# A change to a kernel

A Trainium2 kernel in raw Bass. Each change is traced through the code before it is run; then its result is given, and at the end why.

## The inputs

From the reference program:

~~~python
D_MODEL = 1024
BATCH = 1
SEQ = 256
DEPTH = 2
HEAD_DIM = 64
HEADS_PER_GROUP = 4
GROUP_WIDTH = HEADS_PER_GROUP * HEAD_DIM
N_MIXERS = 4
D_MIX = N_MIXERS * GROUP_WIDTH
MLA_Q_RANK = 192
MLA_KV_RANK = 128
MLA_NOPE_DIM = HEAD_DIM
MLA_ROPE_DIM = 32
MLA_V_DIM = HEAD_DIM
ROPE_THETA = 10000.0
Q_BLOCK = 128
MOBA_BLOCK = 256
MOBA_TOPK = 3
MOBA_Q_CHUNK = 32
CONV_WIDTH = 31
NUM_BUCKETS = 32
MAX_DISTANCE = 1024
NORM_EPS = 1e-6
COLS_MLA = MLA_Q_RANK + MLA_KV_RANK + MLA_ROPE_DIM
COLS_SB = 3 * GROUP_WIDTH
COLS_MOBA = 3 * GROUP_WIDTH
COLS_CONV = 2 * GROUP_WIDTH
COLS_GATE = D_MIX
D_IN_PROJ = COLS_MLA + COLS_SB + COLS_MOBA + COLS_CONV + COLS_GATE
SPLITS = [COLS_MLA, COLS_MLA + COLS_SB, COLS_MLA + COLS_SB + COLS_MOBA,
          COLS_MLA + COLS_SB + COLS_MOBA + COLS_CONV]
CHUNK = 64
N_MIXERS_2 = 2
GLA_HEADS = 4
GLA_DK = D_MODEL // 2
GLA_DV = D_MODEL
GLA_DK_HEAD = GLA_DK // GLA_HEADS
GLA_DV_HEAD = GLA_DV // GLA_HEADS
GLA_GATE_RANK = 16
MAX_REL = 128
def setup_inputs(seed=0):
    out = dict(first_inputs(seed))
    for name, value in second_inputs(seed + 1).items():
        if name != "x":
            out[name + "_2"] = value
    return out
def setup_inputs(seed=0):
    import zlib
    import numpy as np
    out = dict(_drawn_inputs(seed))
    spreads = {}
    factors = {'mla_q_norm_g': 5.222,
     'mla_kv_norm_g': 2.984,
     'conv_ln_b': 3.386,
     'gla_b_gk_2': 7.111,
     'gla_g_norm_2': 23.59,
     'att_b_in_2': 7.52,
     'att_rel_bias_2': 5.903}
    for name, (base, spread) in spreads.items():
        noise = np.random.default_rng([zlib.crc32(name.encode()), seed]).standard_normal(out[name].shape)
        drawn = base * np.exp(spread * noise) if base else spread * noise
        out[name] = __import__('jax').numpy.asarray(drawn.astype(out[name].dtype))
    for name, factor in factors.items():
        out[name] = (out[name] * factor).astype(out[name].dtype)
    return out
~~~

## The kernel

This version passes the check below. Parts that the changes do not touch are left out, as marked.

~~~python
from contextlib import ExitStack
import itertools
import math
import concourse.bass as bass
from concourse import mybir
import numpy as np
F32 = mybir.dt.float32
U32 = mybir.dt.uint32
I32 = mybir.dt.int32
ALU = mybir.AluOpType
ACT = mybir.ActivationFunctionType
P = 128
S = 256
# ... lines 14 to 58 left out
NCOLB = 168
# ... lines 60 to 80 left out
        self.sem, self.per = sem, per
# ... lines 82 to 85 left out
        self.eng, self.sem, self.n = eng, sem, 0
# ... lines 87 to 94 left out
def build(nc, x, units, cols, small, post_g, consts, onehot, rel_bias, crow_in, colb_in,
          ln_rows, low_in, gk_in, att_line, v_row, out):
    with ExitStack() as ctx:
        def sb(name, shape, dt=F32):
            return ctx.enter_context(nc.sbuf_tensor(name, shape, dt))
        def sem(name):
            return ctx.enter_context(nc.semaphore(name))
# ... lines 102 to 153 left out
        colb = sb("colb", [P, NCOLB])
# ... lines 155 to 212 left out
        shsc = view2(4 * KC)
        ucoef = view2(4, 2, KC)
        ytmp = view2(NT, D)
        stay = 3 * D + 2 * D + 4 * KC + 8 * KC + NT * D
        view3 = views(stay)
        low = view3(S)
        state = view3(3, H, S)
        la, las = (state[:, i].rearrange("p h s -> p (h s)").rearrange("p (t d) -> p t d", t=NT) for i in range(2))
        cum = state[:, 2]
        epos, eneg, eend = view3(H, S), view3(H, S), view3(H, S)
        qf, qb, kf, kb, ke = (view3(H, S) for _ in range(5))
        ken = view3(NT, H, P)
        vg = yT.rearrange("p k s -> p (k s)").rearrange("p (t d) -> p t d", t=NT)
        att = view3(H, NT, P)
        view4 = views(stay)
        hsum = view4(3, 4, P)
        relu = view4(2, S)
        hid = view4(3, 2, S)
        tline = view4(H, S)
        tcur = view4(H, S)
        vrow = view4(D)
        vcur = view4(GW)
        bcur = view4(4)
        tsum = view4(4, 4, P)
        prod = view4(7, P)
        csum = view4(7, P)
        qk4 = view4(2, 2, S)
        v4 = view4(NT, GW)
        dlast, slast = view4(D), view4(512)
        at_end, flat_tsum = arena[:, stay:stay + UNIT], tsum.rearrange("p i k n -> p (i k n)")
        gate_dram = nc.dram_tensor("gate_scratch", (2 * DEPTH, D), F32, kind="Internal").ap()
        rr_dram = nc.dram_tensor("rr_scratch", (H, 384), F32, kind="Internal").ap()
        landed = [sem(f"landed{i}") for i in range(SLOTS)]
        used = [sem(f"used{i}") for i in range(SLOTS)]
        x_in = [sem(f"x_in{t}") for t in range(NT)]
        ident_in, pre_in = sem("ident_in"), sem("pre_in")
        const_in, rel_in, relb_in, line_in, rr_out, y_out = (sem(n) for n in (
            "const_in", "rel_in", "relb_in", "line_in", "rr_out", "y_out"))
        layer_in, sm_in, gb_in = event("layer_in", 16), event("sm_in", 16), event("gb_in", 16)
        act_step, dve_step = sem("act_step"), sem("dve_step")
        ones_ready, rr_psum, rr_ready = sem("ones_ready"), sem("rr_psum"), sem("rr_ready")
        crow_landed, crow_tanh = sem("crow_landed"), sem("crow_tanh")
        x_new = event("x_new", 2)
        ss_ready = event("ss_ready", 2)
        ms_ready = event("ms_ready", 2)
        xs_ready = event("xs_ready", 4)
        htp_ready = event("htp_ready", 4)
        ht_act, ht_dve = event("ht_act", 3 * KC // 2), event("ht_dve", KC // 2)
        mu_ready = event("mu_ready", 2)
        ssm_ready = event("ssm_ready", 1)
        cn_ready = event("cn_ready", 4)
        cnp_ready = event("cnp_ready", 1)
        ct_ready = event("ct_ready", 3)
        th_ready = event("th_ready", 1)
        xg_ready = event("xg_ready", 1)
        gate_tanh, silu_ready = event("gate_tanh", 4), event("silu_ready", 4)
        up_ready = event("up_ready", 2)
        upc_ready = event("upc_ready", 6)
        qk_ready = event("qk_ready", 4)
        v_ready = event("v_ready", 2)
        z_ready = event("z_ready", 2)
        pad_ready = event("pad_ready", 3)
        spl_ready = event("spl_ready", 1)
        nl_ready = event("nl_ready", 3)
        sfx_ready = event("sfx_ready", 3)
        lbs_ready = event("lbs_ready", 3)
        ex_ready = event("ex_ready", 1)
        at_ready = event("at_ready", 2)
        rope_ready = event("rope_ready", 4)
        qkp_ready = event("qkp_ready", 4)
        qkT_ready = event("qkT_ready", 4)
        rinv_ready = event("rinv_ready", 8)
        score_ready, nm_ready, exp_ready, pn_ready = (event(n, 8) for n in (
            "score_ready", "nm_ready", "exp_ready", "pn_ready"))
        ptp_ready, pt_ready, pv_ready = (event(n, 8) for n in ("ptp_ready", "pt_ready", "pv_ready"))
        osb_ready = event("osb_ready", 1)
        y_ready = event("y_ready", 5)
        conv_ready = event("conv_ready", 2)
        cvp_ready = event("cvp_ready", 3)
        cnat_ready = event("cnat_ready", 2)
        z_conv = event("z_conv", 2)
        osq_ready, sso_ready = event("osq_ready", 4), event("sso_ready", 2)
        fixed_ready = sem("fixed_ready")
        colb_ready, gla_in, lnrow_in, line2_in = (sem(n) for n in ("colb_ready", "gla_in", "lnrow_in", "line2_in"))
        gcol_ready, gate_out, row_in = sem("gcol_ready"), sem("gate_out"), [sem(f"row_in{g}") for g in range(2 * DEPTH)]
        tb_ready = sem("tb_ready")
        modc_used, coef_ready = event("modc_used", 2), event("coef_ready", 2)
        tp_ready = event("tp_ready", 4)
        y_part = sem("y_part")
        var_ready, root_ready = event("var_ready", NT), event("root_ready", NT)
        us_act, us_dve = event("us_act", 3 * KC // 2), event("us_dve", KC // 2)
        xn_ready, xu_ready = event("xn_ready", 2), event("xu_ready", 1)
        lowp_ready, low_ready, lgp_ready, las_ready = (sem(n) for n in ("lowp_ready", "low_ready", "lgp_ready", "las_ready"))
        la_ready, cump_ready, cum_ready, decay_ready = (sem(n) for n in ("la_ready", "cump_ready", "cum_ready", "decay_ready"))
        qkm_ready, gate_ready = sem("qkm_ready"), sem("gate_ready")
        attp_ready, att_ready, kep_ready, ken_ready = (sem(n) for n in ("attp_ready", "att_ready", "kep_ready", "ken_ready"))
        stp_ready, st0_ready, st_ready = sem("stp_ready"), sem("st0_ready"), sem("st_ready")
        og_psum, og_sq, og_ready, ogp_ready, yg_ready = (sem(n) for n in (
            "og_psum", "og_sq", "og_ready", "ogp_ready", "yg_ready"))
        relu_ready, hid_ready = event("relu_ready", 5), event("hid_ready", SEVEN + 4)
        hsum_ready, wsum_ready, seven_ready = event("hsum_ready", SEVEN), event("wsum_ready", SEVEN), event("seven_ready", 1)
        up_half, prod_ready = event("up_half", SEVEN), event("prod_ready", 2 * SEVEN - 1)
        tsum_ready, usum_ready = event("tsum_ready", 3), event("usum_ready", SEVEN - 1)
        last_product = event("last_product", 6)
        last_up, bank_free = event("last_up", 3), event("bank_free", 1)
        GATE_ROW = {(0, 0): 0, (0, 1): 1, (1, 0): 0, (1, 1): 2}
        wsum = yT[:].rearrange("p a b -> p (a b)").rearrange("p (i n) -> p i n", i=4)
        wsum_last = gateT[:].rearrange("p a b -> p (a b)").rearrange("p (i n) -> p i n", i=4)
        usum = [b[:].rearrange("p a b -> p (a b)").rearrange("p (i k n) -> p i k n", i=4, k=4) for b in (ytmp, gateT)]
        SB = G + A[1:4]
        LAST_BANKS = (A[0], A[2], A[1], A[3])
        OUT_PARTS = ((0, slice(0, D)), (1, slice(0, 512)), (1, slice(512, D)))
        bc_ready, cur_ready = event("bc_ready", 1), event("cur_ready", 2)
        qa_ready, ka_ready = event("qa_ready", 2), event("ka_ready", 2)
        v4_ready, oq_ready = event("v4_ready", 2), event("oq_ready", 1)
        asum = [b.rearrange("p (i k n) -> p i k n", i=4, k=4) for b in (
            arena[:, stay:stay + UNIT], gateT[:].rearrange("p a b -> p (a b)"), ytmp[:].rearrange("p a b -> p (a b)"))]
        asum_ready, quad_tsum, quad_drained, pool_step = (sem(n) for n in ("asum_ready", "quad_tsum", "quad_drained", "pool_step"))
        QUAD_BANKS = ((G[0], G[1]), (G[2], G[0]), (G[1], G[2]))
        four = lambda b: b.rearrange("p (i k n) -> p i k n", i=4, k=4)
        flat = lambda b: b[:].rearrange("p a b -> p (a b)")
        mix_tsum = four(flat(xs))
        MIX_SUMS = [four(flat((ytmp, gateT)[u % 2])) for u in range(7)]
        MIX_SUMS.append(four(state[:, 0:2].rearrange("p i h s -> p (i h s)")))
        MIX_BANKS = ((G[2], G[3]), (A[2], A[3]), (G[2], G[3]), (A[2], A[3]), (A[0], A[1]), (A[2], A[3]),
                     (G[0], G[1]), (G[2], G[3]))
        MIX_OUT = [[ke[:, 2 * u + c].rearrange("p (t n) -> p t n", t=NT) for c in range(2)] for u in range(2)]
        MIX_OUT += [[vg[:, :, S * u + c * P:S * u + (c + 1) * P] for c in range(2)] for u in range(4)]
        MIX_OUT += [[gateT[:, 2 * u + c].rearrange("p (t n) -> p t n", t=NT) for c in range(2)] for u in range(2)]
        mix_tmp = [b[:, 0:384].rearrange("p (i n) -> p i n", i=3) for b in (
            ken.rearrange("p t h d -> p (t h d)"), cum.rearrange("p h s -> p (h s)"))]
        msum_ready, mtsum_ready, mix_drained = (sem(n) for n in ("msum_ready", "mtsum_ready", "mix_drained"))
        w_gated, sum_ready, dev_ready = (sem(n) for n in ("w_gated", "sum_ready", "dev_ready"))
        sx, nmean = sb("sx", [P, 2 * NT]), sb("nmean", [P, NT])
        dump = tsum.rearrange("p i k n -> p (i k n)")[:, 0:D]
        ow_ready, oi_ready, op_ready, ob_ready = (event(*e) for e in (
            ("ow_ready", 8), ("oi_ready", 2), ("op_ready", 7), ("ob_ready", 4)))
        TURN_BANKS = (G[0], G[1], A[2], G[2])
        OUT_UNITS = DEPTH * [(U_O0, U_O1, U_O2, U_O3)] + [tuple(N_GLA + GW_AT[12 + w] for w in range(4))]
        OUT_UNITS.append(tuple(N_ATT + 12 + w for w in range(4)))
        MIXER, HEADS = DEPTH, DEPTH + 1
        row = lambda b: b.rearrange("p h s -> p (h s)")
        two = lambda b: [b[:, i].rearrange("p (k n) -> p k n", k=2) for i in range(H)]
        OUT_W.append([[row(kf), row(kb), row(qb), row(ke)],
                      [row(eneg), row(eend), ken.rearrange("p t h d -> p (t h d)"), row(epos)]])
        OUT_D.append([two(att.rearrange("p h t q -> p h (t q)")), two(qf)])
        OUT_W.append([[ada[:], xs[:, 1, :], row(tline), crow[:]],
                      [at_end[:, 0:D], flat_tsum[:, 0:D], at_end[:, D:2 * D], flat_tsum[:, D:2 * D]]])
        OUT_D.append([[b[:, S * i:S * (i + 1)].rearrange("p (k n) -> p k n", k=2) for i in range(H)] for b in (dlast, vrow)])
        HEADS_S = [hid[:, i].rearrange("p c s -> p (c s)") for i in range(3)] + [slast]
        MIX_S = [state[:, i // 2, i % 2 * 2:i % 2 * 2 + 2].rearrange("p h s -> p (h s)") for i in range(4)]
        OUT_BANKS = DEPTH * [(A[3], G[0], G[1], A[1], A[2], A[0], G[2])] + [(A[0], G[0], G[2], G[1], A[1], A[3], A[2]),
                                                                        (G[0], G[1], A[0], G[3], A[1], G[2], A[2])]
        OUT_BLOCKS = ((0, 0), (0, 1), (1, 1), (1, 0))
        out_block = [gateT[:].rearrange("p a b -> p (a b)")[:, 512 * i:512 * (i + 1)] for i in range(4)]
        def tile_banks(s, t):
            return (G[3], G[1]) if (s, t) == (3, 1) else (G[t], G[2 + t])
        def wait_landed(eng, turns, n):
            eng.wait_ge(landed[n % SLOTS], 16 * (turns + n // SLOTS + 1))
        def wait_used(eng, turns, n):
            eng.wait_ge(used[n % SLOTS], turns + n // SLOTS + 1)
        N_UNITS = units.shape[0]
        block = ctx.enter_context(nc.Block())
        @block.sync
        def _(sp):
            sp.dma_start(xt[:, 0, :], x[0, 0:P, :]).then_inc(x_in[0], 16)
            sp.dma_start(ident, consts[:, K_ID:K_ID + P]).then_inc(ident_in, 16)
            for s in range(SLOTS):
                w = [t.rearrange("p (k n) -> p k n", k=4)[:, :, 0:MLA_IN if s <= U_MLA1 else 512] for t in (raw[:, s, :], units[s, :, :])]
                sp.dma_start(w[0], w[1]).then_inc(landed[s], 16)
                if s == U_MLA0:
                    sp.dma_start(xt[:, 1, :], x[0, P:S, :]).then_inc(x_in[1], 16)
                if s == U_MLA1:
                    sp.dma_start(oneh[:], onehot).then_inc(rel_in, 16)
                if s == 3:
                    sp.dma_start(kst[:, P:], consts[:, P:]).then_inc(const_in, 16)
            with sp.Fori(1, N_UNITS // SLOTS) as i:
                for s in range(SLOTS):
                    sp.wait_ge(used[s], i)
                    sp.dma_start(raw[:, s, :], units[i * SLOTS + s, :, :]).then_inc(landed[s], 16)
            for i, (t, c) in enumerate(OUT_PARTS):
                sp.wait_ge(xu_ready.sem, xu_ready.at(3, i + 1))
                sp.dma_start(out[0, t * P:(t + 1) * P, c], xt[:, t, c]).then_inc(y_out, 16)
            sp.wait_ge(y_out, 16 * len(OUT_PARTS))
        @block.gpsimd
        def _(pool):
            ch = Chain(pool, pool_step)
            pool.memset(zeros[:], 0.0).then_inc(fixed_ready, 1)
            pool.memset(eps[:], LN_EPS).then_inc(fixed_ready, 1)
            pool.memset(eps_x[:], EPS).then_inc(fixed_ready, 1)
            pool.memset(relb[:], 1.0).then_inc(ones_ready, 1)
            for l in range(DEPTH):
                pool.dma_start(pre[:, l, :], cols[l, :, C_PRE:C_PRE + KC]).then_inc(pre_in, 16)
            def layer_pads(l):
                for b in (qT, kT):
                    pool.memset(b[QD:P, :, :], 0.0).then_inc(pad_ready.sem, 1)
                pool.wait_ge(pad_ready.sem, pad_ready.at(l, 2))
                pool.memset(cT[QR - P:P, 1, :], 0.0).then_inc(pad_ready.sem, 1)
                pool.wait_ge(pad_ready.sem, pad_ready.at(l, 3))
            def layer_vectors(l):
                if l > 0:
                    pool.wait_ge(x_new.sem, x_new.at(l, 2))
                pool.dma_start(col[:], cols[l, :, :]).then_inc(layer_in.sem, 16)
                wait_used(pool, T1 * l, U_MLA1)
                if l == 0:
                    pool.dma_start(crow[:], crow_in.to_broadcast([P, D])).then_inc(crow_landed, 16)
                pool.dma_start(sm[:], small[l, :, :]).then_inc(sm_in.sem, 16)
                layer_pads(l)
                wait_used(pool, T1 * l, U_CA)
                pool.dma_start(gb[:], post_g[l, :, :].to_broadcast([P, D])).then_inc(gb_in.sem, 16)
            pool.wait_ge(ones_ready, 1)
            pool.dma_start(relb[0:NB, :], rel_bias).then_inc(relb_in, 16)
            pool.wait_ge(xs_ready.sem, xs_ready.at(0, 1))
            def store_gate(g):
                pool.wait_ge(gcol_ready, g + 1)
                pool.dma_start(gate_dram[g, :].rearrange("(p k) -> p k", p=P), gcol[:, g, :]).then_inc(gate_out, 16)
                pool.wait_ge(gate_out, 16 * (g + 1))
            def load_gate(g):
# ... lines 431 to 437 stand in the diff
            pool.dma_start(rr_dram, rr[:]).then_inc(rr_out, 16)
            pool.wait_ge(rr_out, 16)
            pool.dma_start(zline[:], bass.AP(rr_dram.tensor, 0, [[1, P], [384, H], [1, S]])).then_inc(line_in, 16)
            pool.wait_ge(line_in, 16)
            pool.tensor_copy(moba_bias[:], zline[:, :, ::-1]).then_inc(fixed_ready, 1)
            store_gate(0)
            for l in range(1, DEPTH):
                layer_vectors(l)
            store_gate(1)
            pool.wait_ge(x_new.sem, 2 * DEPTH + 2)
            for g in range(2):
                load_gate(g)
            pool.dma_start(ln_row[:].rearrange("p g d -> p (g d)"), ln_rows[0, :, :].to_broadcast([P, 2 * D])).then_inc(lnrow_in, 16)
            pool.memset(att[:], 0.0).then_inc(fixed_ready, 1)
            def norm_rows(s):
                pool.wait_ge(xu_ready.sem, xu_ready.at(s - 1, 1))
                pool.dma_start(ln_row[:].rearrange("p g d -> p (g d)"), ln_rows[s, :, :].to_broadcast([P, 2 * D])).then_inc(lnrow_in, 16)
            norm_rows(1)
            pool.wait_ge(xn_ready.sem, xn_ready.at(0, 2))
            pool.dma_start(vrow[:], v_row.to_broadcast([P, D])).then_inc(line2_in, 16)
            def quad_weights(u):
                n = N_ATT + 3 + u
                w = raw[:, n % SLOTS, :].rearrange("p (k n) -> p k n", k=KC)
                a = [[w[:, 4 * k:4 * k + 4, c * P:(c + 1) * P] for k in range(2)] for c in range(2)]
                d = asum[u % 3]
                wait_landed(pool, 0, n)
                if u >= 3:
                    wait_used(pool, 0, n - 3)
                ch.do(pool.tensor_tensor(d[:, 0], a[1][0], a[1][1], ALU.add))
                ch.do(pool.tensor_tensor(d[:, 2], a[0][0], a[1][0], ALU.subtract))
                ch.sync(1)
                ch.do(pool.tensor_tensor(d[:, 1], d[:, 0], a[0][0], ALU.subtract))
                ch.sync()
                pool.tensor_tensor(d[:, 3], a[0][1], d[:, 1], ALU.subtract).then_inc(asum_ready, 1)
            def head_lines(qd):
                pool.dma_start(tline[:], bass.AP(att_line.tensor, 384 * H * qd, [[1, P], [384, H], [1, S]])).then_inc(line2_in, 16)
            def projection_biases(qd):
                pool.tensor_copy(bcur[:], colb[:, B_QK + 4 * qd:B_QK + 4 * qd + 4]).then_inc(bc_ready.sem, 1)
            def head_biases(qd):
                pool.wait_ge(line2_in, 16 * (qd + 2))
                pool.tensor_copy(vcur[:], vrow[:, GW * qd:GW * (qd + 1)]).then_inc(cur_ready.sem, 1)
                pool.tensor_copy(tcur[:], tline[:, :, ::-1]).then_inc(tb_ready, 1)
                pool.wait_ge(tb_ready, qd + 1)
                pool.memset(tcur[0:CHUNK, :, S - CHUNK:], NEG).then_inc(cur_ready.sem, 1)
                if qd < H - 1:
                    head_lines(qd + 1)
            head_lines(0)
            projection_biases(0)
            head_biases(0)
            store_gate(2)
            load_gate(2)
            store_gate(3)
            load_gate(3)
            pool.wait_ge(xn_ready.sem, xn_ready.at(1, 2))
            quad_weights(0)
            pool.wait_ge(quad_tsum, 1)
            quad_weights(1)
            quad_weights(2)
            for qd in range(H - 1):
                pool.wait_ge(nm_ready.sem, HE + H * qd + 1)
                projection_biases(qd + 1)
                if qd < H - 2:
                    quad_weights(3 * qd + 3)
                pool.wait_ge(nm_ready.sem, HE + H * qd + H)
                head_biases(qd + 1)
                if qd < H - 2:
                    quad_weights(3 * qd + 4)
                    quad_weights(3 * qd + 5)
            norm_rows(2)
            norm_rows(3)
        @block.scalar
        def _(act):
            ch = Chain(act, act_step)
            def head_exp(h0, j):
                b = j % 2
                act.wait_ge(nm_ready.sem, h0 + j + 1)
                ch.do(act.activation(probs[:, b, 0:P], probs[:, b, 0:P], ACT.Exp, scale=-1.0,
                                     bias=nm[:, b, 0:1], accum_out=rsum[:, b, 0:1]))
                act.activation(probs[:, b, P:384], probs[:, b, P:384], ACT.Exp, scale=-1.0,
                               bias=nm[:, b, 1:2], accum_out=rsum[:, b, 1:2]).then_inc(exp_ready.sem, 1)
# ... lines 518 to 529 left out
            act.wait_ge(fixed_ready, 3)
# ... lines 531 to 788 left out
        def _(dve):
# ... lines 790 to 815 left out
            def gate_columns(g, n):
                wait_used(dve, 0, n)
                dve.wait_ge(colb_ready, 16)
                dve.scalar_tensor_tensor(gcol[:, g, :], gacc[:, g, :], 1.0, colb[:, B_GATE + KC * g:B_GATE + KC * (g + 1)],
# ... lines 820 to 872 left out
            def coefficients(s):
# ... lines 874 to 876 left out
                dve.wait_ge(colb_ready, 16)
                dve.tensor_tensor(shsc[:, c], acc[:, lay, c], colb[:, B_ADA + 32 * lay + 16 * i:B_ADA + 32 * lay + 16 * (i + 1)],
# ... lines 879 to 884 left out
                else:
                    g, b = (colb[:, c + 8 * (s - 1):c + 8 * s] for c in (B_LNG, B_LNB))
# ... lines 887 to 960 left out
            for l in range(DEPTH):
# ... lines 962 to 1049 left out
                dve.wait_ge(fixed_ready, 4)
# ... lines 1051 to 1498 left out
            dve.wait_ge(fixed_ready, 5)
# ... lines 1500 to 1534 left out
            for q in range(4):
# ... lines 1536 to 1540 left out
                for i in range(2):
                    c = 2 * q + i
                    dve.scalar_tensor_tensor(yT[:, c, :], TURN_BANKS[q][:, i * S:(i + 1) * S], colb[:, B_GN + c:B_GN + c + 1],
# ... lines 1544 to 1649 left out
        def _(pe):
# ... lines 1651 to 1731 left out
            pe.wait_ge(fixed_ready, 1)
# ... lines 1733 to 2352 left out
def lay_out(i):
# ... lines 2354 to 2408 left out
    colb = np.concatenate([columns(b_ada[:, [0, 1, 3, 4]].reshape(-1)), columns(ln_g[:3].reshape(-1)),
# ... lines 2410 to 2418 left out
    return {
# ... lines 2420 to 2422 left out
        "colb": colb, "ln_rows": np.stack([ln_g, ln_b], 1).reshape(4, 1, 2 * D),
# ... lines 2424 to 2436 left out
~~~

## The check

Each version is built for the chip and then run in the instruction-level simulator with its race detector on. The run must end, and the outputs must be finite and agree with the reference within bounds. A version can fail by a data race, a semaphore race, a deadlock, NaN or inf, wrong values, a read of memory that it has not written, or a refusal by the build. The simulator fills memory that was never written with NaN and refuses most reads of bytes that still belong to an earlier tile.

## Change 1, to the kernel above

~~~diff
--- before.py
+++ after.py
@@ -431,7 +431,8 @@
                 pool.dma_start(gate_row[:, GATE_ROW[g // 2, g % 2], :], gate_dram[g:g + 1, :].to_broadcast([P, D])).then_inc(
                     row_in[g], 16)
             layer_vectors(0)
-            pool.dma_start(colb[:], colb_in).then_inc(colb_ready, 16)
+            pool.memset(colb[:], 0.0).then_inc(fixed_ready, 1)
+            pool.dma_start(colb[:], colb_in, accum_op=ALU.add).then_inc(colb_ready, 16)
             pool.dma_start(wlow[:].rearrange("p k r -> p (k r)"), low_in).then_inc(gla_in, 16)
             pool.dma_start(wgk[:], gk_in).then_inc(gla_in, 16)
             pool.wait_ge(rr_ready, 1)
~~~

### Trace

1. The diff has one hunk, in the gpsimd block after `layer_vectors(0)`. It adds `pool.memset(colb[:], 0.0)` with +1 on `fixed_ready`. It also turns the plain load of `colb` ([P, 168] F32, SBUF) into an accumulating DMA, `accum_op=ALU.add`, still +16 on `colb_ready`. Buffer touched: `colb`. Semaphores: `fixed_ready` (one extra count) and `colb_ready` (total unchanged).

2. Legality. An accumulating DMA may be issued only from GpSimd, and this one is `pool.dma_start`. The source `colb_in` is loaded into an F32 tile and built from float columns, so no cast is visible. The memset writes SBUF from Pool, which is allowed. The destination is the full tile, each element named once. Nothing printed points to a build refusal, and no space is added.

3. Intended values. 0.0 + `colb_in` equals `colb_in`, and without the memset the accumulate would read unwritten bytes. The result is right only if the memset has landed before the DMA reads `colb`.

4. Does anything order the memset before the DMA? The two lines are adjacent on the Pool queue: `pool.memset(colb[:], 0.0).then_inc(fixed_ready, 1)` and then `pool.dma_start(colb[:], colb_in, accum_op=ALU.add)`. No `wait_ge` stands between them. The last waits ahead of them are inside `layer_vectors(0)`: `pad_ready` at (0, 2) and (0, 3), then `wait_used(pool, 0, U_CA)`. All of these are passed before the memset is issued, so they say nothing about its completion. The DMA has no wait of its own.

5. Could queue order serve? The memset runs on the eight Q7 cores. The DMA's data is moved by SDMA engines, which do not wait on semaphores; any wait has to be on the issuing sequencer. The Trainium skill's GPSIMD engine reference says that an instruction's completion gates what waits on its semaphore and does not hold back the next Pool instruction. Its DMA page adds that an accumulate reads its destination and writes it later, with nothing holding the bytes in between. So the memset's write of `colb` and the DMA's read and write of `colb` are unordered on any schedule.

6. The kernel handles the same pair elsewhere with a wait: `pool.memset(relb[:], 1.0).then_inc(ones_ready, 1)` is followed by `pool.wait_ge(ones_ready, 1)` before `pool.dma_start(relb[0:NB, :], rel_bias)`. The new pair has no counterpart.

7. Counts on `fixed_ready`. Before: zeros 1, eps 2, eps_x 3, `moba_bias` copy 4, `att` memset 5. After: zeros 1, eps 2, eps_x 3, `colb` memset 4, `moba_bias` 5, `att` 6. `pe.wait_ge(fixed_ready, 1)` and `act.wait_ge(fixed_ready, 3)` keep their meaning, since the first three increments are untouched.

8. `dve.wait_ge(fixed_ready, 4)`, inside `for l in range(DEPTH)`, used to cover the `moba_bias` copy. It is now met by the `colb` memset, ahead of the `rr_ready` wait, the `rr_out` store, the `line_in` load and `pool.tensor_copy(moba_bias[:], zline[:, :, ::-1])`. The lines after that wait are left out, so the reader of `moba_bias` is not seen. The wait no longer covers the copy's write, which would be a second unordered pair if that reader has no other guard.

9. `dve.wait_ge(fixed_ready, 5)` used to cover `pool.memset(att[:], 0.0)`. It is now met at the `moba_bias` copy. The `att` memset comes after `pool.wait_ge(x_new.sem, 2 * DEPTH + 2)` and the gate loads, so this guard is weakened as well. The use of `att` is in omitted lines.

10. Are there semaphore races? Every `fixed_ready` increment comes from Pool compute instructions in program order, and the three opening memsets already increment without waits between them. The new one is preceded by long waits, and the next increment follows the `rr_ready`, `rr_out` and `line_in` waits. `colb_ready` still has its single +16. No semaphore race is seen here.

11. Deadlock: `fixed_ready` gains a count and all its waits are `wait_ge`, so none becomes unreachable. `colb_ready` still reaches 16, so the DVE waits in `gate_columns` and `coefficients` end.

12. Ranking. The memset against the accumulating DMA on `colb` is unordered on every schedule and is met early in the Pool stream. The shifted `fixed_ready` thresholds come later and point to the same class. Wrong values could follow, but the race detector should report the access pair first. The forecast is a data race on `colb`.

Verdict before the run: it fails with a data race (chance of passing: 3 in 100).

### Result

The version failed with a data race.

~~~text
RaceCondition: Single-core race (core 0)
READ(colb) without proper synchronization with prior op WRITE(colb) which is Pool instruction #19, but this READ is only synchronized with Pool instructions through #17. The current op is SDMA packets on SWDGE queue 0 (qPoolDynamic) engines 0,1,2,3,4,5,6,7,8,9,10,11,12,13,14,15 (#7 on engine 0).
Prior Instruction I-147 :  PL Memset out=[dt.float32@colb_set:[[168, 128], [1, 168]]] mode=Const constant=0  update:S[fixed_ready]++1
Current Instruction I-148 :  PL DMACopy out=[dt.float32@colb_set:[[168, 128], [1, 168]]] in=[dt.float32@colb_dram_set:[[168, 128], [1, 168]]] queue=qPoolDynamic mode=Copy oob_is_err=True cce_op=AluOpType.add single_packet=False ant_dge_precooked=False  update:S[colb_ready]+=16
~~~

## Trying a fix

Step 4 found it: the WRITE is Pool #19, I-147's memset of `colb`; the READ is I-148's accumulating DMA, synchronized only through #17. The DMA needs a wait at `fixed_ready` 4. Steps 8 and 9 give the shifted DVE counts, so those waits need 5 and 6.

~~~diff
--- before.py
+++ after.py
@@ -433,4 +433,5 @@
             layer_vectors(0)
             pool.memset(colb[:], 0.0).then_inc(fixed_ready, 1)
+            pool.wait_ge(fixed_ready, 4)
             pool.dma_start(colb[:], colb_in, accum_op=ALU.add).then_inc(colb_ready, 16)
             pool.dma_start(wlow[:].rearrange("p k r -> p (k r)"), low_in).then_inc(gla_in, 16)
@@ -1049,5 +1050,5 @@
                                              b[:].rearrange("p (c s) -> p c s", c=2), ALU.mult,
                                              ALU.mult).then_inc(y_ready.sem, 1)
-                dve.wait_ge(fixed_ready, 4)
+                dve.wait_ge(fixed_ready, 5)
                 scores_max(0)
                 scores_max(1)
@@ -1498,5 +1499,5 @@
             ada_unit_1(ADA_1[5], 5)
             mixer_sums(7)
-            dve.wait_ge(fixed_ready, 5)
+            dve.wait_ge(fixed_ready, 6)
             for t in range(NT):
                 dve.wait_ge(attp_ready, t + 1)
~~~

The count 4 needs the three opening memsets and the `colb` memset, so the DMA starts after the zeros have landed. The DVE waits again cover the `moba_bias` copy and the `att` memset. Later increments follow the Pool wait, and the new increment follows the `pad_ready` waits, so no semaphore race is expected. The remaining risk is a wait on `fixed_ready` in a left-out line, or an unseen reader of `colb`; both seem unlikely. Chance of passing: 91 in 100.

The patched version passed the check.

The run confirms that the patch as a whole passes; the version was not run on a chip. The added wait cures the fault: the accumulate starts only after the zeros have landed. It gives up the overlap of the memset with the DMA's issue, which the change cannot keep. The DVE thresholds 5 and 6 restore the old cover of `moba_bias` and `att`, but no run tested those two hunks alone.

## Why change 1 failed

The rule comes from the Trainium skill's GPSIMD page: completion gates what waits on an instruction's semaphore, so a place ahead of the DMA on the Pool queue does not make the memset's writes land before the DMA's accesses. Before the change the plain load only wrote `colb`, with no memset ahead of it to follow.

Whether a chip is exposed too, with an accumulate reading stale `colb` bytes or a late zero overwriting the sum, is not shown by this run.

The trace in hindsight. Steps 4 and 5 decided it, and they hold. Recounted, `fixed_ready` ran to 5 before and 6 after, with the `colb` memset as 4, as step 7 has it. Steps 8 and 9 rest on left-out lines for the readers of `moba_bias` and `att`; the message names neither, so no run shows whether they would have raced. The result settles the legality doubt of step 2: the build accepted the accumulating DMA.

To carry over. When a DMA reads or writes a tile that an engine instruction ahead of it writes, check for a wait before the DMA that covers that instruction's completion, even when both are issued from the Pool queue. When an added instruction increments a counted semaphore, recount the thresholds that stand for later increments of it.
